# A change to a kernel

A Trainium2 kernel in raw Bass. Each change is traced through the code before it is run; then its result is given, and at the end why.

## The inputs

From the reference program:

~~~python
D_MODEL = 1024
BATCH = 1
SEQ = 1024
DEPTH = 2
DEC_BATCH = 8
DEC_SEQ = 4
PAST_LEN = 4096
PAGE_SIZE = 128
N_HEADS = 8
HEAD_DIM = 64
N_KV_HEADS = 2
GROUP = N_HEADS // N_KV_HEADS
ATTN_W = N_HEADS * HEAD_DIM
KV_W = N_KV_HEADS * HEAD_DIM
CONV_W = D_MODEL - ATTN_W
CONV_K = 3
WINDOW = 128
BLOCK = 128
W_BUF = min(WINDOW, PAST_LEN)
ROPE_THETA = 10000.0
PLE_DIM = 256
EPS = 1e-6
SCALE = HEAD_DIM ** -0.5
NEG = -1e30
IN_W = 2 * ATTN_W + 2 * KV_W + 4 * CONV_W
SPLITS = (ATTN_W, ATTN_W + KV_W, ATTN_W + 2 * KV_W, 2 * ATTN_W + 2 * KV_W,
          2 * ATTN_W + 2 * KV_W + CONV_W, 2 * ATTN_W + 2 * KV_W + 2 * CONV_W,
          2 * ATTN_W + 2 * KV_W + 3 * CONV_W)
kernel_name = "hymba_swa_sink_shortconv_ple_step"
_drawn_inputs = setup_inputs
def setup_inputs(seed: int = 0) -> dict:
    key = jax.random.key(seed)
    ks = jax.random.split(key, 18)
    f32 = jnp.float32
    n = lambda k, s, sc: jax.random.normal(k, s, f32) * sc
    return {
        "x_prompt": n(ks[0], (BATCH, SEQ, D_MODEL), 1.0),
        "x_sample": n(ks[1], (DEC_BATCH, DEC_SEQ, D_MODEL), 1.0),
        "cache_k": n(ks[2], (DEPTH, DEC_BATCH, W_BUF, N_KV_HEADS, HEAD_DIM), 1.0),
        "cache_v": n(ks[3], (DEPTH, DEC_BATCH, W_BUF, N_KV_HEADS, HEAD_DIM), 1.0),
        "state_conv": n(ks[4], (DEPTH, DEC_BATCH, CONV_K - 1, CONV_W), 1.0),
        "p_prompt": n(ks[5], (DEPTH, BATCH, SEQ, PLE_DIM), 1.0),
        "p_sample": n(ks[6], (DEPTH, DEC_BATCH, DEC_SEQ, PLE_DIM), 1.0),
        "g_norm": 1.0 + n(ks[7], (DEPTH, D_MODEL), 0.05),
        "w_in": n(ks[8], (DEPTH, D_MODEL, IN_W), D_MODEL ** -0.5),
        "sinks": n(ks[9], (DEPTH, N_HEADS), 0.5),
        "conv_w": n(ks[10], (DEPTH, CONV_K, CONV_W), CONV_K ** -0.5),
        "w_out": n(ks[11], (DEPTH, D_MODEL, D_MODEL), D_MODEL ** -0.5),
        "w_pg": n(ks[12], (DEPTH, D_MODEL, D_MODEL), D_MODEL ** -0.5),
        "w_pp": n(ks[13], (DEPTH, PLE_DIM, D_MODEL), PLE_DIM ** -0.5),
        "g_final": 1.0 + n(ks[14], (D_MODEL,), 0.05),
    }
def setup_inputs(seed=0):
    import zlib
    import numpy as np
    out = dict(_drawn_inputs(seed))
    spreads = {}
    factors = {'sinks': 8.0}
    for name, (base, spread) in spreads.items():
        noise = np.random.default_rng([zlib.crc32(name.encode()), seed]).standard_normal(out[name].shape)
        drawn = base * np.exp(spread * noise) if base else spread * noise
        out[name] = __import__('jax').numpy.asarray(drawn.astype(out[name].dtype))
    for name, factor in factors.items():
        out[name] = (out[name] * factor).astype(out[name].dtype)
    return out
~~~

## The kernel

This version passes the check below. Parts that the changes do not touch are left out, as marked.

~~~python
from contextlib import ExitStack
import concourse.bass as bass
from concourse import mybir
F32 = mybir.dt.float32
F32R = mybir.dt.float32r
U32 = mybir.dt.uint32
ALU = mybir.AluOpType
ACT = mybir.ActivationFunctionType
AX = mybir.AxisListType
P = 128
NEG = -1e30
EPS = 1e-6
def hybrid_trunk(nc, x_prompt, x_sample, cache_k, cache_v, state_conv, p_prompt, p_sample, g_norm, w_in,
# ... lines 14 to 16 left out
    DEPTH, D = g_norm.shape
    SEQ = x_prompt.shape[1]
    DB, DS, _ = x_sample.shape
    NS = DB * DS
    T = SEQ + NS
    KT = D // P
    NCH = 3
    CH = T // NCH
    NB = SEQ // P
    PLE = p_prompt.shape[3]
    KP = PLE // P
    HD = cache_k.shape[4]
    H = sinks.shape[1]
    G = H // 2
# ... lines 31 to 34 left out
    LASTB = T - P
    assert T == NCH * CH and CH <= 512 and KT == 8 and HD == 64 and WB == P and G == 4 and CW == 4 * P
# ... lines 37 to 39 left out
    A_TILES = [("k", 0, C_K)] + [("q", t, C_Q) for t in range(4)] + [("v", 0, C_V)]
    for j in range(4):
        A_TILES += [("cg", j, C_CG), ("hc", j, C_HC), ("gc", j, C_GC), ("bg", j, C_BG)]
    A_TILES += [("ga", t, C_GA) for t in range(4)]
    NA = len(A_TILES)
# ... lines 45 to 51 stand in the diff
    P_LOADS, P_TURNS = (1, 4, 6), (2, 4, 6)
    def start_of(u):
        return AT0 + 12 * u // 5
    def at_slot(slot, **after):
        return [u for u in range(2 * NB) for d in after.values() if start_of(u) + d == slot]
# ... lines 57 to 62 left out
    def loads_of(w):
# ... lines 64 to 66 left out
        return 3 if f < NA + KT else 2
    def loaded_count(w):
        return 16 * sum(loads_of(i) for i in range(w % 2, w + 1, 2))
    def last_group(w):
        l, f = divmod(w, FT)
        if f < NA + KT:
            return l * GROUPS + NCH * f + NCH - 1
        return l * GROUPS + A_SLOTS + B_SLOTS + 2 * (NCH * (f - NA - KT) + NCH) - 1
    def uses(bank, g):
        return (g + 3 - bank) // 4
    def gates(l, kind, j, c):
        return l * B_SLOTS + (0 if kind == "gc" else 4 * NCH) + NCH * j + c + 1
# ... lines 79 to 83 left out
    with ExitStack() as ctx:
        at = [nc.sbuf_base + (-nc.sbuf_base) % 32]
        def place(name, shape, dtype, offset=None):
            n = 4
            for s in shape[1:]:
                n *= s
            if offset is None:
                offset = at[0]
# ... lines 92 to 103 stand in the diff
            vc.append(place(f"vc{i}", [P, DB, P], F32, lo + 4 * T + 8192)[0])
            pw.append(place(f"pw{i}", [P, 2, 8, P], F32R, lo + 4 * T + 4096)[0])
            if i == 0:
                xfin, _ = place("xfin", [P, KT, T], F32, off)
                ynat, _ = place("ynat", [P, 2, D], F32, lo)
            else:
                xnat, _ = place("xnat", [P, NB + 1, D], F32, off)
        stage, _ = place("stage", [P, 2, KT + KP, P], F32)
        ws, _ = place("ws", [P, 2, 2, KT + KP, P], F32R)
        kT, off = place("kT", [P, T], F32)
        vsb, _ = place("vsb", [P, NB // 2, 2, 2, HD], F32R)
        vsmp, _ = place("vsmp", [P, P], F32)
        cosT, cos_at = place("cosT", [P, T], F32)
        sinT, _ = place("sinT", [P, T], F32)
        qst, _ = place("qst", [P, 2, G, P], F32R, cos_at)
        kst, _ = place("kst", [P, 2, 2, 2 * P], F32R, cos_at + 2 * G * P * 4)
        pT, _ = place("pT", [P, 2, KP, T], F32R, off)
        rb, _ = place("rb", [P, T], F32)
        up, off = place("up", [P, 2 + SEQ], F32)
        vraw, _ = place("vraw", [P, T], F32, off)
        us, _ = place("us", [P, DB, 2 + DS], F32)
        acc, _ = place("acc", [P, T], F32, off)
# ... lines 126 to 132 left out
        vlast, _ = place("vlast", [P, P], F32)
        ident, _ = place("ident", [P, P], F32)
        ones, _ = place("ones", [P, P], F32)
# ... lines 136 to 138 left out
        gT, _ = place("gT", [P, DEPTH + 1, KT], F32)
# ... lines 140 to 144 left out
        nr, _ = place("nr", [P, 7, NB + 1], F32)
# ... lines 146 to 153 left out
        ytmp = yc[:, 0:T].rearrange("p (c n) -> p c n", c=NCH)
# ... lines 155 to 157 left out
        ring = psum("ring", [P, 4, 512])
# ... lines 159 to 162 left out
        x_turns = [aux[:, 0:2, :], aux[:, 2:4, :], ring[:, 2:4, :]]
        y_turns = [pS] + [ring[:, i:i + 2, :].rearrange("p a n -> p (a n)") for i in (0, 2)]
        y_turns.append(aux[:, 2:4, :].rearrange("p a n -> p (a n)"))
# ... lines 166 to 168 left out
        Y_AT = (0, 3, 0, 1, 2, 0, 1, 2, 0)
        def y_part(b):
            return [p for p, (a, z) in enumerate(PARTS) if a <= b < z][0]
        def y_of(b):
            return ynat[:, b, :] if b < 2 else xnat[:, b, :]
        def y_stored(b):
# ... lines 175 to 181 stand in the diff
            vc_in q_packed cur_taken qk_hi qk_lo scores_done scores_taken negm_done exp_done probs_ready inverse_ready
            p_turned pt_taken ph_done pl_done masked pv_done o_shifted o_taken dcache_done dcache_taken
            gate_out sum_ready hi_out mix_split mid_split out_split sig_out sq_out acc_done
            tail_ready tail_turned tail_taken tail_out p_in p_turned2 p_hi p_lo pad_ready
            gf_in y_scaled y_turned y_ready0 y_ready1 y_out cache_out dve_step pool_step""".split()
        S = {n: ctx.enter_context(nc.semaphore(n)) for n in names}
        const_made, consts_in = S["const_made"], S["consts_in"]
        loaded = [S["loaded0"], S["loaded1"]]
        free = [S[f"free{i}"] for i in range(4)]
        y_ready = [S["y_ready0"], S["y_ready1"]]
        x_in = [ctx.enter_context(nc.semaphore(f"x_in{b}")) for b in range(NB + 1)]
        group_done, w_hi, w_lo, w_used, w_scaled = (S[n] for n in ("group_done", "w_hi", "w_lo", "w_used", "w_scaled"))
        def cols(c):
            return slice(c * CH, (c + 1) * CH)
        def xblock(b):
            return (b * P, P) if b < NB else (SEQ, NS)
        block = ctx.enter_context(nc.Block())
        @block.sync
        def _(sp):
            for l in range(DEPTH):
                for f in range(FT):
# ... lines 203 to 209 stand in the diff
                        sp.wait_ge(w_lo, w - 1)
                        sp.wait_ge(w_hi, w - 1)
                    if f < NA:
                        kind, j, c0 = A_TILES[f]
                        src = w_in[l].rearrange("(k p) n -> p k n", p=P)
                        if kind in ("q", "ga"):
                            for i in range(2):
                                c = c0 + (j + 4 * i) * HD
                                sp.dma_start(stage[:, s, 0:KT, i * HD:(i + 1) * HD],
                                             src[:, :, c:c + HD]).then_inc(loaded[s], 16)
                        else:
                            c = c0 + j * P
                            sp.dma_start(stage[:, s, 0:KT, :], src[:, :, c:c + P]).then_inc(loaded[s], 16)
                    elif f < NA + KT:
# ... lines 224 to 230 left out
                    else:
                        c = (f - NA - KT) * P
                        sp.dma_start(stage[:, s, 0:KT, :], w_pg[l, :, c:c + P]
                                     .rearrange("(t p) n -> p t n", p=P)).then_inc(loaded[s], 16)
                        sp.dma_start(stage[:, s, KT:KT + KP, :], w_pp[l, :, c:c + P]
                                     .rearrange("(t p) n -> p t n", p=P)).then_inc(loaded[s], 16)
                    if w == 2:
                        with nc.allow_non_contiguous_dma("a few small vectors, one value to a partition"):
                            for i in range(DEPTH):
                                for r in range(3):
                                    sp.dma_start(cwT[:, i, r, :], conv_w[i, r].rearrange("(k p) -> p k", p=P))\
                                      .then_inc(consts_in, 16)
                                sp.dma_start(sink[:, i, :], sinks[i:i + 1, :].to_broadcast([P, H])).then_inc(consts_in, 16)
                            sp.dma_start(dmask[:], decode_mask).then_inc(consts_in, 16)
                            sp.dma_start(gT[:, DEPTH, :], g_final.rearrange("(k p) -> p k", p=P)).then_inc(S["gf_in"], 16)
                    if f == (1 if l else 2):
                        if l == 0:
                            sp.wait_ge(S["x_turned"], NB + 1)
# ... lines 249 to 252 left out
                        sp.dma_start(cosT[:], rope_cos).then_inc(S["tables_in"], 16)
                        sp.dma_start(sinT[:], rope_sin).then_inc(S["tables_in"], 16)
                        sp.dma_start(comb[0:2 * DB, :, :].rearrange("p a n -> p (a n)"),
                                     state_conv[l].rearrange("b r n -> (b r) n")).then_inc(S["sc_in"], 16)
                        sp.dma_start(kside, cache_k[l].rearrange("b k g d -> k b (g d)")).then_inc(S["kc_in"], 16)
# ... lines 258 to 275 left out
            for b in range(NB + 1):
# ... lines 277 to 279 left out
                else:
                    sp.dma_start(y_sample.rearrange("b s d -> (b s) d"), xnat[P - NS:P, b, :]).then_inc(S["y_out"], 16)
# ... lines 282 to 285 left out
        def _(pool):
            pool.memset(ident[:], 0.0).then_inc(S["pool_step"], 1)
            pool.memset(prev_mask[:], 1.0).then_inc(S["pool_step"], 1)
            pool.wait_ge(S["pool_step"], 2)
            pool.affine_select(out=ident[:], in_=ident[:], compare_op=ALU.not_equal, fill=1.0, base=0,
                               pattern=[[-1, P]], channel_multiplier=1).then_inc(const_made, 1)
            pool.affine_select(out=prev_mask[:], in_=prev_mask[:], compare_op=ALU.is_gt, fill=0.0, base=0,
                               pattern=[[1, P]], channel_multiplier=-1).then_inc(const_made, 1)
# ... lines 294 to 300 stand in the diff
                cur, prev = dict(compare_op=ALU.is_ge, channel_multiplier=-1), dict(compare_op=ALU.is_gt, channel_multiplier=1)
                for part, ready in enumerate((S["ph_done"], S["pl_done"])):
                    own = slice(4 * part, 4 * part + 4)
                    pool.wait_ge(ready, l * 2 * NB + u + 1)
                    pool.affine_select(out=halves[:, 0, own], in_=halves[:, 1, own], fill=0.0, base=0,
# ... lines 306 to 314 left out
            for l in range(DEPTH):
                for f in range(FT):
                    w = l * FT + f
                    s, n = w % 2, KT if f < NA + KT else KT + KP
                    pool.wait_ge(loaded[s], loaded_count(w))
                    if f < NA:
                        for k in range(0, n, 2):
                            part = stage[:, s, k:k + 2, :]
                            scaled = nc.gpsimd.tensor_tensor(part, part, gT[:, l, k:k + 2].rearrange("p (k a) -> p k a", a=1)
                                                             .to_broadcast([P, 2, P]), ALU.mult)
                        scaled.then_inc(w_scaled, 1)
                    masks(l, f, (1, 2, 3))
                    pool.wait_ge(w_hi, w + 1)
                    for k in range(0, n, 2):
                        rest = nc.gpsimd.tensor_tensor(ws[:, s, 1, k:k + 2, :], stage[:, s, k:k + 2, :],
                                                       ws[:, s, 0, k:k + 2, :].bitcast(F32), ALU.subtract)
# ... lines 331 to 342 stand in the diff
                        mm = nc.tensor.matmul(out, ws[:, w % 2, wp, kw, :], x[:, xp, kx, cs],
                                              start=(i == 0 and wp == 0 and xp == 0), stop=(i == n - 1 and wp == 1))
                mm.then_inc(group_done, 1)
            def scores(l, u):
# ... lines 347 to 357 left out
            def turn(l, u):
                pe.wait_ge(S["probs_ready"], count(l, u) + 1)
                pe.wait_ge(S["pl_done"], l * 2 * NB + u)
                for t in range(4):
                    mm = nc.tensor.transpose(pT1[:, t * P:(t + 1) * P], combs[u % 2][:, t, :], ident[:])
# ... lines 363 to 378 left out
            def decode_cache(l):
                mx = 1 - l % 2
                pe.wait_ge(S["q_packed"], l + 1)
                pe.wait_ge(S["kc_taken"], l + 1)
                pe.wait_ge(S["v_taken"], 2 * (l + 1))
                pe.wait_ge(S["v_lo"], 2 * (l + 1))
# ... lines 385 to 389 left out
            def decode_scores(l, g):
                rows = slice(g * HD, (g + 1) * HD)
# ... lines 392 to 405 left out
            def decode_pv(l, g):
                rows = slice(g * HD, (g + 1) * HD)
                pe.wait_ge(S["pt_taken"], 4 * l + 2 * (g + 1))
                pe.wait_ge(S["o_taken"], l * (2 * NB + 1))
                pe.wait_ge(S["sc_taken"], l + 1)
# ... lines 411 to 433 left out
            def turn_y(b):
                t0 = b * P if b < NB else LASTB
                pe.wait_ge(S["y_scaled"], B_SLOTS - 2 + y_part(b))
                last = [i for i in range(b) if Y_AT[i] == Y_AT[b]]
                if last:
                    pe.wait_ge(*y_stored(last[-1]))
                elif Y_AT[b] in (1, 2):
                    for i in (2 * Y_AT[b] - 2, 2 * Y_AT[b] - 1):
                        pe.wait_ge(free[i], uses(i, DEPTH * GROUPS))
                for k in range(KT):
                    mm = nc.tensor.transpose(y_turns[Y_AT[b]][:, k * P:(k + 1) * P], xfin[:, k, t0:t0 + P], ident[:])
                mm.then_inc(S["y_turned"], 1)
            def broadcast(l):
                pe.wait_ge(S["diag_done"], l + 1)
                for b in range(NB):
                    mm = nc.tensor.matmul(pS[:, b * P:(b + 1) * P], ones[:], diag[:, b, :], start=True, stop=True)
                    if b == 3:
                        mm.then_inc(S["bcast_done"], 1)
                mm = nc.tensor.matmul(pO[:, 0:P], ones[:], diag[:, NB, :], start=True, stop=True)
                mm.then_inc(S["bcast_done"], 1)
            def turn_x(b):
                n = xblock(b)[1]
                pe.wait_ge(x_in[b], 16)
                if b >= 3:
                    pe.wait_ge(S["x_lo"], b - 2)
                for k in range(KT):
                    mm = nc.tensor.transpose(x_turns[b % 3][:, k // 4, (k % 4) * P:(k % 4) * P + n],
# ... lines 461 to 466 stand in the diff
                g0 = l * GROUPS
                for f in range(NA):
# ... lines 469 to 483 stand in the diff
                            broadcast(l)
                        if s == KC_TURN:
                            pe.wait_ge(S["kc_in"], 16 * (l + 1))
                            pe.wait_ge(S["rb_done"], 3 * (l + 1))
                            for b in range(DB):
                                mm = nc.tensor.transpose(pS[:, b * P:(b + 1) * P], kside[:, b, :], ident[:])
                            mm.then_inc(S["kc_turned"], 1)
                        if s == SC_TURN:
                            pe.wait_ge(S["sc_in"], 16 * (l + 1))
                            for j in range(4):
                                mm = nc.tensor.transpose(pO[:, j * 2 * DB:(j + 1) * 2 * DB], comb[0:2 * DB, j, :],
                                                         ident[0:2 * DB, 0:2 * DB])
                            mm.then_inc(S["sc_turned"], 1)
                        if s == V_TURN:
                            for g in range(g0 + 15, g0 + 18):
                                pe.wait_ge(free[g % 4], uses(g % 4, g + 1))
                            pe.wait_ge(S["kc_taken"], l + 1)
                            pe.wait_ge(S["sc_taken"], l + 1)
                            for b in range(NB):
                                nc.tensor.transpose(pS[:, b * P:(b + 1) * P], vraw[:, b * P:(b + 1) * P], ident[:])
                            mm = nc.tensor.transpose(pO[0:NS, 0:P], vraw[:, SEQ:T], ident[:])
                            mm.then_inc(S["v_turned"], 1)
# ... lines 506 to 528 left out
                for f in range(KT):
                    w = l * FT + NA + f
                    pe.wait_ge(w_lo, w + 1)
                    for c in range(NCH):
                        waits = None
                        if f == 0:
                            waits = lambda i, c=c: (S["mix_split"], l * B_SLOTS + NCH * i + c + 1)
                        group(g0 + NCH * f + c, w, mx, [(k, k) for k in (4, 5, 6, 7, 0, 1, 2, 3)], cols(c), waits)
# ... lines 537 to 551 left out
                for f in range(KT):
                    w = l * FT + NA + KT + f
                    pe.wait_ge(w_lo, w + 1)
                    for c in range(NCH):
# ... lines 556 to 560 left out
                        waits = None
                        if f == 0:
                            waits = lambda i, c=c: (S["mid_split"], l * B_SLOTS + NCH * i + c + 1)
                        group(g0 + 2 * s + 1, w, xa, [(k, k) for k in range(KT)], cols(c), waits)
# ... lines 565 to 579 left out
        def _(sc):
            def split_weights(w):
                f = w % FT
                n = KT if f < NA + KT else KT + KP
                if f < NA:
                    sc.wait_ge(w_scaled, (w // FT) * NA + f + 1)
                else:
                    sc.wait_ge(loaded[w % 2], loaded_count(w))
                if w >= 2:
                    sc.wait_ge(group_done, last_group(w - 2) + 1)
                    sc.wait_ge(w_lo, w - 1)
                nc.scalar.activation(ws[:, w % 2, 0, 0:n, :], stage[:, w % 2, 0:n, :], ACT.Copy).then_inc(w_hi, 1)
            def bank(g):
                sc.wait_ge(group_done, g + 1)
                return ring[:, g % 4, 0:CH]
# ... lines 595 to 608 stand in the diff
                                     accum_out=nr[r0:P, 6, b:b + 1]).then_inc(S["x_sq"], 1)
            for b in range(NB + 1):
                t0, n = xblock(b)
                sc.wait_ge(S["x_turned"], b + 1)
                src = x_turns[b % 3].rearrange("p a (k n) -> p (a k) n", n=P)[:, :, 0:n]
# ... lines 614 to 623 stand in the diff
                nc.scalar.activation(nr[:, 1, bs], nr[:, 0, bs], ACT.Sqrt).then_inc(S["root_done"], 1)
            def y_evict(b):
                sc.wait_ge(S["y_turned"], b + 1)
                sc.wait_ge(S["r_done"], 1 + y_part(b))
                nc.scalar.activation(y_of(b), y_turns[Y_AT[b]], ACT.Copy, scale=nr[:, 5, b:b + 1])\
                  .then_inc(y_ready[1], 1)
            sums = 0
            for l in range(DEPTH):
                xa, mx = act[l % 2], act[1 - l % 2]
                m = 1 - l % 2
                g0 = l * GROUPS
                for s in range(A_SLOTS):
                    f, c = s // NCH, s % NCH
                    w = l * FT + f
                    kind, j, _ = A_TILES[f]
                    g = g0 + s
                    freed = (free[g % 4], uses(g % 4, g + 1))
                    if c == 0 and w >= 1:
                        split_weights(w + 1)
# ... lines 643 to 649 left out
                    for u in at_slot(s, split=-3):
                        b, gg = u // 2, u % 2
                        own, other = slice(gg * HD, (gg + 1) * HD), slice((1 - gg) * HD, (2 - gg) * HD)
                        if u < 2:
                            sc.wait_ge(S["roped"], 5 * (l + 1))
                        else:
                            sc.wait_ge(S["scores_done"], count(l, u - 2) + 1)
                        tok = slice(b * P, (b + 1) * P)
                        key = slice(b % 2 * P, (b % 2 + 1) * P)
                        nc.scalar.activation(qst[own, gg, :, :], raw[m][own, :, tok], ACT.Copy).then_inc(S["qk_hi"], 1)
                        nc.scalar.activation(kst[own, gg, 0, key], kT[own, tok], ACT.Copy).then_inc(S["qk_hi"], 1)
                        nc.scalar.activation(kst[other, gg, 0, key], kT[own, tok], ACT.Copy).then_inc(S["qk_hi"], 1)
# ... lines 662 to 670 stand in the diff
                        sc.wait_ge(S["bcast_done"], 2 * l + 2)
                        nc.scalar.activation(rb[:, 512:SEQ], pS[:, 512:SEQ], ACT.Copy).then_inc(S["rb_done"], 1)
                        nc.scalar.activation(rb[:, SEQ:T], pO[:, P - NS:P], ACT.Copy).then_inc(S["rb_done"], 1)
                    if s == V_TURN:
                        sc.wait_ge(S["v_turned"], l + 1)
                        src = pS.rearrange("p (b g d) -> p b g d", g=2, d=HD)
                        nc.scalar.activation(vsa[m][:, :, :, 0, :], src[:, 0:NB // 2], ACT.Copy).then_inc(S["v_hi"], 1)
                        nc.scalar.activation(vsb[:, :, :, 0, :], src[:, NB // 2:NB], ACT.Copy).then_inc(S["v_hi"], 1)
                        nc.scalar.activation(vlast[:], pS[:, (NB - 1) * P:NB * P], ACT.Copy).then_inc(S["v_taken"], 1)
                        nc.scalar.activation(vsmp[0:NS, :], pO[0:NS, 0:P], ACT.Copy).then_inc(S["v_taken"], 1)
                    if s == KC_TURN:
                        sc.wait_ge(S["kc_turned"], l + 1)
                        nc.scalar.activation(kcT[m][:], pS.rearrange("p (b n) -> p b n", n=P), ACT.Copy)\
                          .then_inc(S["kc_taken"], 1)
                    if s == SC_TURN:
                        sc.wait_ge(S["sc_turned"], l + 1)
                        nc.scalar.activation(scT[:], pO[:, 0:8 * DB].rearrange("p (j n) -> p j n", j=4), ACT.Copy)\
                          .then_inc(S["sc_taken"], 1)
                    if 1 <= f < 6 and c == 0:
# ... lines 690 to 700 stand in the diff
                        for t in range(4):
                            scaled = nc.scalar.activation(combs[u % 2][:, t, :], combs[u % 2][:, t, :], ACT.Copy,
                                                          scale=st[:, 6, t:t + 1])
                        scaled.then_inc(S["probs_ready"], 1)
                    if kind in ("gc", "ga"):
                        sc.wait_ge(*freed)
                        nc.scalar.activation(gate[:, s % 2, :], gate[:, s % 2, :], ACT.Silu).then_inc(S["gate_out"], 1)
                    for gg in decode_at(s, 4):
                        if gg == 1:
                            sc.wait_ge(S["pv_done"], l * NU + 2)
                            nc.scalar.activation(raw[m][:, :, SEQ:T].rearrange("p h (b s) -> p b h s", s=DS),
                                                 pO[:, 0:P].rearrange("p (b h s) -> p b h s", h=G, s=DS), ACT.Copy)\
                              .then_inc(S["o_taken"], 1)
                    for u in at_slot(s, pv=6):
# ... lines 715 to 717 left out
                        nc.scalar.activation(ot[own, :], pO[other, :], ACT.Copy).then_inc(S["o_shifted"], 1)
                    for u in at_slot(s, turn=4):
                        sc.wait_ge(S["p_turned"], count(l, u) + 1)
                        sc.wait_ge(S["pv_done"], count(l, u))
                        dst = pw[m][:, 0 if u < 2 else 1, 0:4, :].rearrange("p a n -> p (a n)")
                        nc.scalar.activation(dst, pT1, ACT.Copy).then_inc(S["ph_done"], 1)
                    for u in at_slot(s, cur=0):
                        b = u // 2
                        sc.wait_ge(S["scores_done"], count(l, u) + 1)
                        nc.scalar.activation(combs[u % 2], pS4[:, :, b % 2 * P:(b % 2 + 1) * P], ACT.Copy).then_inc(S["cur_taken"], 1)
# ... lines 728 to 733 left out
                    for gg in decode_at(s, 0):
                        sc.wait_ge(S["dcache_done"], l + 1)
                        src = pS[:, 0:2 * P].rearrange("p (b g n) -> p g b n", g=2, n=G * DS)[:, gg]
# ... lines 737 to 740 left out
                    if s == TAILS:
                        sc.wait_ge(S["tail_turned"], l + 1)
                        ctail = comb[:].rearrange("p a n -> p (a n)")[0:2 + NS, :]
                        nc.scalar.activation(ctail, pS[0:2 + NS, 0:512], ACT.Copy).then_inc(S["tail_taken"], 1)
                        nc.scalar.activation(ptcp[:, 0, 0:P], pS[:, 512:512 + P], ACT.Copy).then_inc(S["tail_taken"], 1)
# ... lines 746 to 754 left out
                        sc.dma_start(new_v_prompt[l, 0].rearrange("k g d -> k (g d)"), vlast[:]).then_inc(out, 16)
# ... lines 756 to 763 left out
                for s in range(B_SLOTS):
# ... lines 765 to 769 left out
                    if c == 0 and f in P_TURNS:
# ... lines 771 to 775 left out
                        nc.scalar.activation(pT[:, 0, :, t0:t0 + n], pS.rearrange("p (k n) -> p k n", k=KP)[:, :, 0:n],
                                             ACT.Copy).then_inc(S["p_hi"], 1)
                g0 += B_SLOTS
                for s in range(B_SLOTS):
# ... lines 780 to 787 left out
                    src = bank(g)
                    if s >= 2:
                        sc.wait_ge(free[(g - 5) % 4], uses((g - 5) % 4, g - 4))
                    nc.scalar.activation(gate[:, s % 2, :], src, ACT.Sigmoid).then_inc(free[g % 4], 1)
                    if l == DEPTH - 1 and s == B_SLOTS - 1:
                        y_root(1)
                    if l < DEPTH - 1:
                        sums += 1
                        high(mx[:, 0, f, cols(c)], s, (S["sum_ready"], sums))
                        last = tmp[:, s % 2, :]
                    else:
                        sc.wait_ge(S["out_split"], l * B_SLOTS + s + 1)
                        last = xfin[:, f, cols(c)]
# ... lines 801 to 804 left out
                    if l == DEPTH - 1:
                        if s == 0:
                            sc.wait_ge(S["gf_in"], 16)
                        nc.scalar.activation(last, last, ACT.Copy, scale=gT[:, DEPTH, f:f + 1]).then_inc(S["y_scaled"], 1)
# ... lines 809 to 813 left out
        def _(ve):
            V = nc.vector
            steps = [0]
            def link(ins):
                steps[0] += 1
                ins.then_inc(S["dve_step"], 1)
                ve.wait_ge(S["dve_step"], steps[0])
            def mean(n, sums, bs=slice(0, NB + 1)):
                V.tensor_scalar(nr[:, 0, bs], sums, 1.0 / D, EPS, ALU.mult, ALU.add).then_inc(S["mean_done"], 1)
            def norm_scale(n, bs=slice(0, NB + 1)):
# ... lines 824 to 827 left out
                last = V.scalar_tensor_tensor(nr[:, 5, bs], nr[:, 4, bs], 1.5, nr[:, 2, bs], ALU.add, ALU.mult)
                if n < DEPTH:
                    link(last)
                else:
                    last.then_inc(S["r_done"], 1)
                    ve.wait_ge(S["r_done"], n - DEPTH + 1)
            def bank(g):
                ve.wait_ge(group_done, g + 1)
                return ring[:, g % 4, 0:CH]
            highs = [0]
            def low(x, t, c, s, done):
                dst, hi = x[:, 1, t, cols(c)], x[:, 0, t, cols(c)]
                highs[0] += 1
                ve.wait_ge(S["hi_out"], highs[0])
                V.tensor_tensor(dst, tmp[:, s % 2, :], hi.bitcast(F32), ALU.subtract).then_inc(done, 1)
            ve.wait_ge(const_made, 5)
            for b in range(NB + 1):
                t0, n = xblock(b)
                ve.wait_ge(S["x_hi"], b + 1)
                src = x_turns[b % 3].rearrange("p a (k n) -> p (a k) n", n=P)[:, :, 0:n]
                V.tensor_tensor(act[0][:, 1, :, t0:t0 + n], src, act[0][:, 0, :, t0:t0 + n].bitcast(F32),
                                ALU.subtract).then_inc(S["x_lo"], 1)
            def add_squares(l, s):
# ... lines 851 to 858 left out
                V.tensor_tensor(acc[:, cols(c)], acc[:, cols(c)], ytmp[:, c, :], ALU.add).then_inc(S["acc_done"], 1)
            def scale_y(b):
                ve.wait_ge(S["y_turned"], b + 1)
                V.tensor_scalar(y_of(b), y_turns[Y_AT[b]], nr[:, 5, b:b + 1], None, ALU.mult).then_inc(y_ready[0], 1)
            def y_norm(part):
# ... lines 864 to 866 left out
                V.scalar_tensor_tensor(nr[:, 0, bs], pT1[:, REST + bs.start:REST + bs.stop], 1.0 / D, nr[:, 4, bs],
                                       ALU.mult, ALU.add).then_inc(S["mean_done"], 1)
                norm_scale(DEPTH + part, bs)
            for l in range(DEPTH):
                xa, mx = act[l % 2], act[1 - l % 2]
                m = 1 - l % 2
                g0 = l * GROUPS
# ... lines 874 to 876 left out
                else:
                    ve.wait_ge(S["x_sq"], NB + 1)
                    mean(l, nr[:, 6, :])
                norm_scale(l)
                V.tensor_tensor(diag[:], ident[:].rearrange("p (a n) -> p a n", a=1).to_broadcast([P, NB + 1, P]),
                                     nr[:, 5, :].rearrange("p (b a) -> p b a", a=1).to_broadcast([P, NB + 1, P]),
                                     ALU.mult).then_inc(S["diag_done"], 1)
                if l == 0:
                    ve.wait_ge(consts_in, CONSTS)
# ... lines 886 to 892 left out
                def behind(s):
# ... lines 894 to 897 left out
                    kind, j, _ = A_TILES[(s - 1) // NCH]
# ... lines 899 to 902 left out
                    elif kind == "gc":
                        ve.wait_ge(S["gate_out"], gates(l, kind, j, c))
                        link(V.tensor_tensor(ytmp[:, c, :], ytmp[:, c, :], gt, ALU.mult))
                    elif kind == "ga":
                        ve.wait_ge(S["gate_out"], gates(l, kind, j, c))
                        ve.wait_ge(S["o_taken"], owned(l, c))
                        V.tensor_tensor(tmp[:, s % 2, :], gt, raw[m][:, j, cols(c)], ALU.mult).then_inc(S["sum_ready"], 1)
# ... lines 910 to 914 left out
                def decode_divide(l, g):
# ... lines 916 to 919 left out
                    V.tensor_scalar(flat, flat, st[:, 6, 0:1], None, ALU.mult).then_inc(S["probs_ready"], 1)
                def scores_of(l, u):
# ... lines 922 to 930 left out
                    V.scalar_tensor_tensor(st[:, 1, :], st[:, 0, :], -SCALE, nsink[:, l, gg * G:(gg + 1) * G],
                                           ALU.mult, ALU.min).then_inc(S["negm_done"], 1)
# ... lines 933 to 935 left out
                def decode_scores_of(l, gg):
# ... lines 937 to 939 left out
                    V.tensor_tensor(flat, pS[:, 512:512 + P + NS], dmask[:, 0:P + NS], ALU.add).then_inc(S["scores_taken"], 1)
                    ve.wait_ge(S["scores_taken"], U + 1)
                    link(V.tensor_reduce(st[:, 0, 0:1], flat, AX.X, ALU.max))
                    V.scalar_tensor_tensor(st[:, 1, 0:1], st[:, 0, 0:1], -SCALE, nsink[:, l, H + gg:H + gg + 1],
                                           ALU.mult, ALU.min).then_inc(S["negm_done"], 1)
# ... lines 945 to 947 left out
                def split_low(l, u):
# ... lines 949 to 955 left out
                    for half in (own, other):
                        V.tensor_tensor(kst[half, gg, 1, key], kT[own, tok],
# ... lines 958 to 965 left out
                def take_o(l, u):
# ... lines 967 to 969 left out
                    V.tensor_tensor(raw[m][own, :, b * P:(b + 1) * P], pO[own, :].rearrange("p (t n) -> p t n", t=4),
                                    ot[own, :].rearrange("p (t n) -> p t n", t=4), ALU.add).then_inc(S["o_taken"], 1)
                for s in range(A_SLOTS):
                    f, c = s // NCH, s % NCH
                    kind, j, _ = A_TILES[f]
# ... lines 975 to 977 left out
                        decode_divide(l, gg)
                    for u in at_slot(s, norm=2):
                        divide(l, u)
                    for u in at_slot(s, o=7):
# ... lines 982 to 995 stand in the diff
                        t = tmp[:, s % 2, :]
                        V.tensor_tensor(t, src, r, ALU.mult).then_inc(fr, 1)
                    elif kind == "gc":
                        V.tensor_tensor(gate[:, s % 2, :], src, r, ALU.mult).then_inc(fr, 1)
                    elif kind == "bg":
# ... lines 1001 to 1014 stand in the diff
                        for gg in range(2):
                            own = slice(gg * HD, (gg + 1) * HD)
                            packed = V.tensor_copy(qps[m][own, gg],
                                                   raw[m][own, :, SEQ:T].rearrange("p h (b s) -> p b h s", s=DS))
                        packed.then_inc(S["q_packed"], 1)
                    if s == V_TURN:
                        src = pS.rearrange("p (b g d) -> p b g d", g=2, d=HD)
                        for i, half in enumerate((vsa[m], vsb)):
                            ve.wait_ge(S["v_hi"], 2 * l + i + 1)
                            if i == 0:
                                ve.wait_ge(S["v_taken"], 2 * (l + 1))
                            V.tensor_tensor(half[:, :, :, 1, :], src[:, i * NB // 2:(i + 1) * NB // 2],
                                            half[:, :, :, 0, :].bitcast(F32), ALU.subtract).then_inc(S["v_lo"], 1)
                        link(V.memset(up[:, 0:2], 0.0))
# ... lines 1029 to 1036 left out
                    if kind == "hc":
                        ve.wait_ge(fr, uses(g % 4, g + 1))
                        ve.wait_ge(free[(g - NCH) % 4], uses((g - NCH) % 4, g - NCH + 1))
                        n = min(CH, SEQ - c * CH)
                        link(V.tensor_tensor(up[:, 2 + c * CH:2 + c * CH + n], t[:, 0:n], ytmp[:, c, 0:n], ALU.mult))
# ... lines 1042 to 1046 left out
                    if kind == "gc":
                        if c == 0:
                            if j == 0:
                                ve.wait_ge(S["sc_taken"], l + 1)
# ... lines 1051 to 1070 left out
                for s in range(B_SLOTS):
# ... lines 1072 to 1076 left out
                    V.tensor_tensor(t, bank(g), xa[:, 0, f, cols(c)].bitcast(F32), ALU.add).then_inc(free[g % 4], 1)
                    ve.wait_ge(free[g % 4], uses(g % 4, g + 1))
                    V.tensor_tensor(t, t, xa[:, 1, f, cols(c)].bitcast(F32), ALU.add).then_inc(S["sum_ready"], 1)
# ... lines 1080 to 1087 left out
                for s in range(B_SLOTS):
# ... lines 1089 to 1101 left out
                    src = bank(g)
                    ve.wait_ge(free[(g + 1) % 4], uses((g + 1) % 4, g + 2))
                    V.tensor_tensor(t, src, gate[:, s % 2, :], ALU.mult).then_inc(free[g % 4], 1)
                    ve.wait_ge(free[g % 4], uses(g % 4, g + 1))
                    if l < DEPTH - 1:
                        link(V.tensor_tensor(t, t, xa[:, 0, f, cols(c)].bitcast(F32), ALU.add))
                        V.tensor_tensor(t, t, xa[:, 1, f, cols(c)].bitcast(F32), ALU.add).then_inc(S["sum_ready"], 1)
                    else:
                        V.tensor_tensor(x, x, t, ALU.add).then_inc(S["out_split"], 1)
# ... lines 1111 to 1134 left out
def kernel(**inputs):
# ... lines 1136 to 1141 left out
    def give(name, a):
        arrays[f"in_{name}_dram"] = a
        args.append(nc.dram_tensor(f"in_{name}_dram", a.shape, _mybir.dt.from_np(a.dtype), kind="ExternalInput").ap())
# ... lines 1145 to 1156 left out
    for i, s in enumerate(outs):
        args.append(nc.dram_tensor(f"out_{i}_dram", s, f32, kind="ExternalOutput").ap())
# ... lines 1159 to 1161 left out
~~~

## The check

Each version is built for the chip and then run in the instruction-level simulator with its race detector on. The run must end, and the outputs must be finite and agree with the reference within bounds. A version can fail by a data race, a semaphore race, a deadlock, NaN or inf, wrong values, a read of memory that it has not written, or a refusal by the build. The simulator fills memory that was never written with NaN and refuses most reads of bytes that still belong to an earlier tile.

## Change 1, to the kernel above

~~~diff
--- before.py
+++ after.py
@@ -45,7 +45,11 @@
     A_SLOTS, B_SLOTS = NCH * NA, NCH * KT
     GROUPS = A_SLOTS + B_SLOTS + 2 * B_SLOTS
     FT = NA + 2 * KT
-    BCAST, KC_TURN, SC_TURN, QPACK, V_TURN = (3, 2), 7, 8, 17, 19
+    BCAST, KC_TURN, SC_TURN, QPACK, V_TURN = (6, 2), 9, 10, 17, 19
+    R_TABLES, ROPES = 7, (8, 9, 11, 13, 16)
+    X_FIRST, X_INSIDE = 4, {0: {3: 4, 6: 5}, 1: {2: 6, 4: 7, 6: 8}}
+    X_SQUARES = {0: (3, 4), 2: (5,), 3: (6,), 4: (7,), 5: (8,)}
+    ROOT = (5, 0)
     D0, AT0 = 20, 26
     TAILS = 70
     NU = 2 * NB + 2
@@ -92,12 +96,14 @@
                 at[0] += n + (-n) % 32
             return nc.alloc_sbuf_tensor_at(name, shape, dtype, offset=offset), offset
         act, raw, rot, qps, vsa, kcT, vc, pw = [], [], [], [], [], [], [], []
+        rotq = []
         for i in range(2):
             a, off = place(f"act{i}", [P, 2, KT, T], F32R)
             lo = off + KT * T * 4
             act.append(a)
             raw.append(place(f"raw{i}", [P, 4, T], F32, off)[0])
             rot.append(place(f"rot{i}", [P, T], F32, lo)[0])
+            rotq.append(place(f"rotq{i}", [P, 4, T], F32, lo + 4 * 4 * T)[0])
             qps.append(place(f"qp{i}", [P, 2, DB, G, DS], F32, lo)[0])
             vsa.append(place(f"vsa{i}", [P, NB // 2, 2, 2, HD], F32R, lo + 4 * T)[0])
             kcT.append(place(f"kcT{i}", [P, DB, P], F32, lo + 4 * T + 4096)[0])
@@ -175,7 +181,7 @@
             e = 0 if b in Y_OF[0] else 1
             return y_ready[e], Y_OF[e].index(b) + 1
         pS4 = pS.rearrange("p (h n) -> p h n", h=4)
-        names = """const_made g_in consts_in x_turned x_hi x_sq x_lo
+        names = """const_made g_in g_turned g_ready consts_in x_turned x_hi x_sq x_lo
             loaded0 loaded1 w_scaled w_hi w_lo w_used group_done free0 free1 free2 free3
             ss_done mean_done root_done r_done diag_done bcast_done rb_done
             rot_in roped tables_in v_turned v_hi v_taken v_lo kc_in kc_turned kc_taken sc_in sc_turned sc_taken
@@ -203,7 +209,7 @@
                     w = l * FT + f
                     s = w % 2
                     if w == 1:
-                        for b in range(0, NB, 2):
+                        for b in range(NB):
                             sp.dma_start(xnat[:, b, :], x_prompt[0, b * P:(b + 1) * P, :]).then_inc(x_in[b], 16)
                         sp.dma_start(xnat[P - NS:P, NB, :], x_sample.rearrange("b s d -> (b s) d")).then_inc(x_in[NB], 16)
                     if w >= 2:
@@ -294,7 +300,7 @@
             pool.memset(ones[:], 1.0).then_inc(const_made, 1)
             pool.memset(neg[:], NEG).then_inc(const_made, 1)
             pool.memset(nr[:, 6, NB:NB + 1], 1.0).then_inc(const_made, 1)
-            pool.wait_ge(S["g_in"], 16)
+            pool.wait_ge(S["g_ready"], 1)
             def mask(l, u):
                 n = 3 * (l * (2 * NB - 2) + u - 2)
                 halves = pw[1 - l % 2]
@@ -331,12 +337,14 @@
                     rest.then_inc(w_lo, 1)
         @block.tensor
         def _(pe):
-            def group(g, w, x, tiles, cs, waits=None, last=None):
+            def group(g, w, x, tiles, cs, waits=None, inside=None):
                 out = ring[:, g % 4, 0:CH]
                 if g >= 4:
                     pe.wait_ge(free[g % 4], g // 4)
                 n = len(tiles)
                 for i, (kw, kx) in enumerate(tiles):
+                    if inside and i in inside:
+                        turn_x(inside[i])
                     if waits:
                         pe.wait_ge(*waits(i))
                     for wp, xp in ((0, 0), (0, 1), (1, 0)):
@@ -461,6 +469,9 @@
                                              xnat[P - n:P, b, k * P:(k + 1) * P], ident[P - n:P, P - n:P])
                 mm.then_inc(S["x_turned"], 1)
             pe.wait_ge(const_made, 5)
+            pe.wait_ge(S["g_in"], 16)
+            rows = DEPTH * KT
+            nc.tensor.transpose(ring[:, 1, 0:rows], vlast[0:rows, :], ident[0:rows, 0:rows]).then_inc(S["g_turned"], 1)
             for l in range(DEPTH):
                 xa, mx = act[l % 2], act[1 - l % 2]
                 m = 1 - l % 2
@@ -469,15 +480,17 @@
                     w = l * FT + f
                     for c in range(NCH):
                         s = NCH * f + c
+                        inside = None
                         if l == 0 and f == 0:
-                            for b in range(3 * c + 3 if c else 0, min(3 * c + 6, NB + 1)):
+                            for b in range(X_FIRST if c == 0 else 0):
                                 turn_x(b)
                             pe.wait_ge(S["x_lo"], 3 * c + 3)
+                            inside = X_INSIDE.get(c)
                         pe.wait_ge(w_lo, w + 1)
                         waits = None
                         if l and f == 0:
                             waits = lambda i, c=c: (S["out_split"], (l - 1) * B_SLOTS + NCH * i + c + 1)
-                        group(g0 + s, w, xa, [(k, k) for k in range(KT)], cols(c), waits)
+                        group(g0 + s, w, xa, [(k, k) for k in range(KT)], cols(c), waits, inside)
                         if s == 0 and l:
                             norm_sums(l * NSQ)
                         if s == BCAST[min(l, 1)]:
@@ -595,14 +608,14 @@
             def high(dst, s, ready):
                 sc.wait_ge(*ready)
                 nc.scalar.activation(dst, tmp[:, s % 2, :], ACT.Copy).then_inc(S["hi_out"], 1)
-            with nc.allow_non_contiguous_dma("a few small vectors, one value to a partition"):
-                sc.dma_start(gT[:, 0:DEPTH, :], g_norm.rearrange("l (k p) -> p l k", p=P)).then_inc(S["g_in"], 16)
-                for b in range(1, NB, 2):
-                    sc.dma_start(xnat[:, b, :], x_prompt[0, b * P:(b + 1) * P, :]).then_inc(x_in[b], 16)
+            sc.dma_start(vlast[0:DEPTH * KT, :], g_norm.rearrange("l (k p) -> (l k) p", p=P)).then_inc(S["g_in"], 16)
+            sc.wait_ge(const_made, 5)
+            nc.scalar.activation(nr[:, 1, 0:1], ones[:, 0:1], ACT.Sqrt)
+            sc.wait_ge(S["g_turned"], 1)
+            nc.scalar.activation(gT[:, 0:DEPTH, :].rearrange("p l k -> p (l k)"), ring[:, 1, 0:DEPTH * KT], ACT.Copy)\
+              .then_inc(S["g_ready"], 1)
             def square_x(b):
                 r0 = P - xblock(b)[1]
-                if b == NB:
-                    sc.wait_ge(const_made, 5)
                 if b:
                     sc.wait_ge(S["x_sq"], b)
                 nc.scalar.activation(diag[r0:P, 0:KT, :].rearrange("p a n -> p (a n)"), xnat[r0:P, b, :], ACT.Square,
@@ -614,10 +627,9 @@
                 nc.scalar.activation(act[0][:, 0, :, t0:t0 + n], src, ACT.Copy).then_inc(S["x_hi"], 1)
                 if b == 0:
                     split_weights(0)
-                for i in {3: (0,), 4: (1, 2), 5: (3,), 6: (4,), 7: (5,), NB: range(6, NB + 1)}.get(b, ()):
+                for i in {3: (0, 1), 5: (2,)}.get(b, ()):
                     square_x(i)
-                if b == 6:
-                    split_weights(1)
+            split_weights(1)
             def y_root(part):
                 bs = slice(*PARTS[part])
                 sc.wait_ge(S["mean_done"], DEPTH + 1 + part)
@@ -662,9 +674,15 @@
                     if s and A_TILES[(s - 1) // NCH][0] == "ga":
                         sums += 1
                         high(mx[:, 0, A_TILES[(s - 1) // NCH][1], cols((s - 1) % NCH)], s, (S["sum_ready"], sums))
-                    if s == 0:
+                    if l == 0:
+                        for b in X_SQUARES.get(s, ()):
+                            square_x(b)
+                    if s == ROOT[min(l, 1)]:
                         sc.wait_ge(S["mean_done"], l + 1)
                         nc.scalar.activation(nr[:, 1, :], nr[:, 0, :], ACT.Sqrt).then_inc(S["root_done"], 1)
+                    if kind in ("k", "q"):
+                        dst = kT[:, cols(c)] if kind == "k" else raw[m][:, j, cols(c)]
+                        nc.scalar.activation(dst, bank(g), ACT.Copy).then_inc(free[g % 4], 1)
                     if s == BCAST[min(l, 1)]:
                         sc.wait_ge(S["bcast_done"], 2 * l + 1)
                         nc.scalar.activation(rb[:, 0:512], pS[:, 0:512], ACT.Copy).then_inc(S["rb_done"], 1)
@@ -690,11 +708,11 @@
                         i = f - 1
                         for h in range(g - NCH, g):
                             sc.wait_ge(free[h % 4], uses(h % 4, h + 1))
-                        sc.wait_ge(S["roped"], 5 * l + i)
                         src = kT[:] if i == 0 else raw[m][:, i - 1, :]
                         for a in range(4):
                             o = a ^ 1
-                            sc.dma_start(rot[m][32 * a:32 * a + 32, :], src[32 * o:32 * o + 32, :])\
+                            dst = rot[m][32 * a:32 * a + 32, :] if i == 0 else rotq[m][32 * a:32 * a + 32, i - 1, :]
+                            sc.dma_start(dst, src[32 * o:32 * o + 32, :])\
                               .then_inc(S["rot_in"], 16)
                     for u in at_slot(s, norm=2):
                         sc.wait_ge(S["inverse_ready"], l * 2 * NB + u + 1)
@@ -982,14 +1000,11 @@
                         take_o(l, u)
                     behind(s)
                     g = g0 + s
-                    src = bank(g)
+                    src = None if kind in ("k", "q") else bank(g)
                     r = rb[:, cols(c)]
-                    if s < 2:
-                        ve.wait_ge(S["rb_done"], 3 * l + (1, 3)[s])
                     fr = free[g % 4]
-                    if kind in ("v", "k", "q"):
-                        dst = {"v": vraw[:, cols(c)], "k": kT[:, cols(c)], "q": raw[m][:, j, cols(c)]}[kind]
-                        V.tensor_tensor(dst, src, r, ALU.mult).then_inc(fr, 1)
+                    if kind == "v":
+                        V.tensor_tensor(vraw[:, cols(c)], src, r, ALU.mult).then_inc(fr, 1)
                     elif kind == "cg":
                         V.tensor_tensor(ytmp[:, c, :], src, r, ALU.mult).then_inc(fr, 1)
                     elif kind == "hc":
@@ -1001,14 +1016,21 @@
                         V.tensor_tensor(tmp[:, s % 2, :], src, ytmp[:, c, :], ALU.mult).then_inc(fr, 1)
                     elif kind == "ga":
                         V.tensor_tensor(gate[:, s % 2, :], src, r, ALU.mult).then_inc(fr, 1)
-                    if 1 <= f < 6 and c == 1:
-                        i = f - 1
+                    if s == R_TABLES:
+                        ve.wait_ge(S["rb_done"], 3 * (l + 1))
+                        ve.wait_ge(S["tables_in"], 32 * (l + 1))
+                        link(V.tensor_tensor(sinT[:], sinT[:], rb[:], ALU.mult))
+                        link(V.tensor_tensor(cosT[:], cosT[:], rb[:], ALU.mult))
+                    if s in ROPES:
+                        i = ROPES.index(s)
                         x = kT[:] if i == 0 else raw[m][:, i - 1, :]
-                        ve.wait_ge(S["tables_in"], 32 * (l + 1))
+                        turned = rot[m][:] if i == 0 else rotq[m][:, i - 1, :]
                         ve.wait_ge(S["rot_in"], 64 * (5 * l + i + 1))
-                        link(V.tensor_tensor(rot[m][:], rot[m][:], sinT[:], ALU.mult))
+                        link(V.tensor_tensor(turned, turned, sinT[:], ALU.mult))
+                        for h in range(g0 + NCH * i, g0 + NCH * i + NCH):
+                            ve.wait_ge(free[h % 4], uses(h % 4, h + 1))
                         link(V.tensor_tensor(x, x, cosT[:], ALU.mult))
-                        V.tensor_tensor(x, x, rot[m][:], ALU.add).then_inc(S["roped"], 1)
+                        V.tensor_tensor(x, x, turned, ALU.add).then_inc(S["roped"], 1)
                     if s == QPACK:
                         ve.wait_ge(S["roped"], 5 * (l + 1))
                         link(V.memset(qps[m][:], 0.0))
~~~

### Trace

1. Hunks in order.
 - Constants: BCAST moves to (6, 2), KC_TURN to 9, SC_TURN to 10. New: R_TABLES, ROPES, X_FIRST, X_INSIDE, X_SQUARES, ROOT.
 - `rotq{i}` is placed at `lo + 4*4*T`.
 - Semaphores `g_turned` and `g_ready` are added.
 - SP loads all x blocks, and Pool waits on `g_ready`.
 - PE `group` may run `turn_x` inside itself. A transpose of g goes into ring bank 1.
 - ACT loads g through `vlast`, does a dummy Sqrt, and spreads the squares over slots 0 to 5. It evicts the k and q banks with no rms factor, and sends rotated copies to `rot` (k) and `rotq` (q). The `roped` wait before the rot DMA goes.
 - DVE drops the k/q evictions, folds `rb` into sinT and cosT at slot 7, and ropes at slots 8, 9, 11, 13 and 16.

2. Does `rotq` fit? T = 1024 + 32 = 1056, so one T row is 4224 bytes and `lo = off + 8*4224 = off + 33792`. `vsa` runs from lo+4224 to lo+8320. `kcT` and `vc` run to lo+16512, and `pw` runs from lo+8320 to lo+16512. `rotq` starts at lo+16896 and is 16896 long, so it ends at lo+33792, exactly the end of `act{i}`. It meets none of these neighbours.

3. Does the g transpose collide in bank 1? PE writes `ring[:, 1, 0:16]` and ACT reads it after `g_turned`. Group 1 also writes bank 1 without a `free` wait (g < 4). But group 0 waits `w_lo` 1, Pool makes that only after `pool.wait_ge(S["g_ready"], 1)`, and ACT increments `g_ready` after its read. Group 1 follows on the PE queue. `vlast` rows 0..15 are written by the DMA that `g_in` covers. Ordered.

4. Do the turns deadlock or collide? At c=0, turns 0..3 run; turn 3 waits `x_lo` 1. Then `x_lo` 3 covers columns 0..352 (blocks 0..2). Inside group 0, turn 4 writes aux 2:4 and turn 5 writes ring 2:4, after `x_lo` 2 and 3. At c=1 the wait is `x_lo` 6, and columns 352..704 need blocks up to 5, which are turned. Turns 6, 7 and 8 run inside group 1. Turn 8 uses ring banks 2:4, while group 1 accumulates in bank 1. Group 2 then waits `x_lo` 9, so banks 2 and 3 are drained. ACT's x loop needs only these turns and `split_weights(0)`, which needs `w_scaled` 1, so every wait can be met.

5. Is the slot order on ACT live? Slots 0..2 wait `group_done` and copy k. Slot 3 runs `split_weights(2)`, needing group 3 done, and PE reaches that since `split_weights(1)` is already issued. Slot 5 waits `mean_done`; DVE's `mean` waits `x_sq` 9, and square 8 is issued earlier in slot 5. PE broadcasts after group 6, ACT fills `rb` in slot 6, and DVE waits it at slot 7. No cycle appears in the printed lines.

6. The mixing of ACT and DVE increments on `free[g % 4]`: groups 0..14 are released by ACT, and from 15 by DVE. Group 15 starts after `free[3]` reached 3, and DVE increments after group 15 is done. One increment at a time is outstanding per bank, so no wait is met by the wrong one.

7. Moved squares mean later reads of `xnat`. What now writes those bytes earlier? `xnat` is placed for i = 1 at `off` of act1, with 9*4096 = 36864 bytes. In layer 0, m = 1. `raw[1]` is at `off`: q tile j occupies j*4224 onward. Slot 3 copies q0 into bytes 0..1408, which is xnat block 0. Before that, slot 3's `square_x(6)` waits `x_sq` 6, so squares 0..5 have finished. The PE turns were consumed through `x_turned`. q1 starts at slot 6, after squares 7 and 8 were issued on ACT, and lies on blocks 1 and 2. This part of the overlap closes.

8. `rot[1]` is at lo = off+33792, length 4224. xnat block 8 holds bytes 32768..36864. The overlap is 33792..36864, which is `xnat[:, 8, 256:1024]` against `rot[1][:, 0:768]`. On partitions, the sample rows are `xnat[P - NS:P, NB, :]`, partitions 96..127. The DMA's a = 3 writes `rot[m][96:128, :]`. So the same bytes on the same partitions are shared.

9. When is each issued? The rot DMA stands under `1 <= f < 6 and c == 0`, so i = 0 at slot 3: `dst = rot[m][32 * a:32 * a + 32, :]`, issued by ACT after the `free` waits for groups 0..2. Square 8 is in `X_SQUARES ... 5: (8,)`, slot 5, and reads `xnat[r0:P, b, :]` with r0 = 96. The square is therefore issued two slots after the overwriting DMA.

10. Does any wait order them? The DMA increments `rot_in`; the printed waiter is DVE at ROPES slot 8 (`64 * (5*l + i + 1)`). `square_x(8)` waits only `x_sq` 8, and its `const_made` wait is moved earlier. The DMA's own waits are the three `free` counts, all raised by ACT's k copies. The removed `roped` wait would be 0 for l = 0, i = 0, so it never held this case. Formerly all squares, block 8 included, ran in the x loop ahead of slot 0 and fed the mean, root and `rb` that k's eviction needed. That chain is gone. The Trainium skill says a DMA's data has landed only once the full semaphore increment has arrived, so issuing it on ACT's queue orders nothing with ACT's later read. Nothing closes this.

11. Is PE's read of block 8 also exposed? `turn_x(8)` runs inside group 1, and its `free` release precedes the DMA, so only the square is exposed. Even a DMA landing fully before slot 5 leaves kT data in the sample rows' sum of squares, so those norms would be wrong.

12. Remaining places. cosT and sinT are scaled once per layer after `tables_in` 32*(l+1), and scaling both keeps RoPE's algebra, with `rb` per token. Rope 4 at slot 16 precedes QPACK 17. The reload guard for layer 1's tables is in lines left out.

13. Weighing: the overlap is certain by address, the DMA is always issued before the read, and no wait lies between them. Wrong sample norms would follow, but the unordered access is met first. The forecast is a data race between the k rotation DMA into `rot1` and `square_x(8)` reading `xnat`.

Verdict before the run: it fails with a data race (chance of passing: 4 in 100).

### Result

The version failed with a data race.

~~~text
RaceCondition: Single-core race (core 0)
READ(xnat_69) without proper synchronization with prior op WRITE(rot1_62) that updates rot_in to 64, but this READ only waited on rot_in >= 0. The prior op is SDMA packets on HWDGE queue of Activation (qActDynamicHW) engines 0,1,2,3,4,5,6,7,8,9,10,11,12,13,14,15 (#4 on engine 0).
Prior Instruction I-9699 : ACT DMACopy out=[dt.float32@rot1_62_set+101376:[[1056, 32], [1, 1056]]] in=[dt.float32@kT_72_set+67584:[[1056, 32], [1, 1056]]] queue=qActDynamicHW mode=Copy oob_is_err=True cce_op=AluOpType.bypass single_packet=False ant_dge_precooked=False  update:S[rot_in]+=16
Current Instruction I-9705 : ACT Activation wait:S[x_sq]>=8 out=[dt.float32@diag_86_set+110592:[[1152, 32], [1, 1024]], dt.float32@nr_104_set+6110:[[63, 32], [1, 1]]] in=[dt.float32@xnat_69_set+892928:[[9216, 32], [1, 1024]], 0, 1, 0] func=ActivationFunctionType.Square  update:S[x_sq]++1
~~~

## Trying a fix

Steps 8 to 10 found this fault: the k rotation DMA of slot 3 is the prior WRITE(rot1_62), raising `rot_in` to 64, and `square_x(8)` of slot 5 is the READ(xnat_69), waiting `x_sq` 8. The repair here is to issue and finish square 8 first. The removed `roped` wait also left successive rotations sharing `rot_in` unordered.

~~~diff
--- before.py
+++ after.py
@@ -49,5 +49,5 @@
     R_TABLES, ROPES = 7, (8, 9, 11, 13, 16)
     X_FIRST, X_INSIDE = 4, {0: {3: 4, 6: 5}, 1: {2: 6, 4: 7, 6: 8}}
-    X_SQUARES = {0: (3, 4), 2: (5,), 3: (6,), 4: (7,), 5: (8,)}
+    X_SQUARES = {0: (3, 4), 1: (5,), 2: (6, 7), 3: (8,)}
     ROOT = (5, 0)
     D0, AT0 = 20, 26
@@ -709,4 +709,6 @@
                         for h in range(g - NCH, g):
                             sc.wait_ge(free[h % 4], uses(h % 4, h + 1))
+                        sc.wait_ge(S["x_sq"], NB + 1)
+                        sc.wait_ge(S["rot_in"], 64 * (5 * l + i))
                         src = kT[:] if i == 0 else raw[m][:, i - 1, :]
                         for a in range(4):
~~~

Square 8 now stands earlier in slot 3 than the DMA, which waits `x_sq` 9, so the read ends before the write. All nine squares are already issued, so the wait can be met. Waiting `rot_in` for the previous rotation orders each batch of 64 after the counted ones. No space changes. The remaining risk is a second fault in left-out guards, such as those of the table reload or `kside`, which the first stop hid. Chance of passing: 80 in 100.

The patched version passed the check.

The patched version passed, though not run on a chip. This is a cure: all nine squares complete before the k rotation is issued. The price is less spreading of the squares, now done by slot 3, and each rotation waiting until the previous one has landed. The run did not test the `rot_in` wait alone. The forecast's risk about the table reload and `kside` was a guess at left-out lines.

## Why change 1 failed

The deciding rule is the Trainium skill's, from its page on DMA: data has landed only at the full semaphore count. Before the change, the k eviction needed the root and `rb` made from every square. A chip can be harmed too: a DMA that lands before the read leaves k data in the sample norms (not run). For the shared count, tile 1's increments at slot 6 could help meet DVE's tile 0 wait (not run).

The trace in hindsight. Steps 8 to 10 decided it, and the message confirms the pair. Step 5 is false in "needing group 3 done": `last_group(0)` is 2, so `split_weights(2)` waits `group_done` 3, meaning groups 0 to 2. Step 6's "from 15 by DVE" stops holding at the Sigmoid groups and at layer 1's k and q groups, whose `free` increments are ACT's; its conclusion does not depend on that.

The trace missed the shared `rot_in`. Step 10 tested the removed `roped` wait for tile 0 alone, although tile 1's DMA at slot 6 can precede DVE's tile 0 wait at slot 8. Step 12 left the table reload guard to unprinted lines; the failing run did not settle it, and the patched version's pass shows no fault there under the check.

To carry over. When a change delays a read of a buffer whose bytes another name reuses, compute the overlap in bytes and partitions and check that the read is ordered before the first new write. When a change removes a wait between DMAs sharing a semaphore, check whether later DMAs can meet an earlier wait.
